# A change to a kernel

A Trainium2 kernel in Tile. Each change is traced through the code before it is run; then its result is given, and at the end why.

## The inputs

From the reference program:

~~~python
D_MODEL = 2048
BATCH = 1
SEQ = 512
DEPTH = 1
HEAD_DIM = 64
A_Q_HEADS = 12
A_KV_HEADS = 4
A_GROUP = A_Q_HEADS // A_KV_HEADS
WINDOW = 128
BLOCK = 128
B_HEADS = 12
C_HEADS = 4
C_HEAD_DIM = 128
MEM_TOKENS = 256
N_BRANCHES = 3
A_WIDTH = A_Q_HEADS * HEAD_DIM
A_KV_WIDTH = A_KV_HEADS * HEAD_DIM
B_WIDTH = B_HEADS * HEAD_DIM
C_WIDTH = C_HEADS * C_HEAD_DIM
EPS = 1e-6
NEG = -1e30
IN_SIZES = (A_WIDTH, A_KV_WIDTH, A_KV_WIDTH, A_WIDTH,
            B_WIDTH, B_WIDTH, B_WIDTH, B_WIDTH, B_HEADS,
            C_WIDTH, C_WIDTH,
            N_BRANCHES * D_MODEL)
IN_WIDTH = sum(IN_SIZES)
IN_OFFSETS = tuple(int(o) for o in np.cumsum(IN_SIZES)[:-1])
kernel_name = "hybrid_swa_fox_memory_gated_block"
_drawn_inputs = setup_inputs
def setup_inputs(seed: int = 0) -> dict:
    key = jax.random.key(seed)
    ks = jax.random.split(key, 20)
    f32 = jnp.float32
    nrm = lambda k, shape: jax.random.normal(k, shape, f32)
    return {
        "x": nrm(ks[0], (BATCH, SEQ, D_MODEL)),
        "mem": nrm(ks[1], (BATCH, MEM_TOKENS, D_MODEL)),
        "norm_gain": 1.0 + 0.02 * nrm(ks[2], (DEPTH, D_MODEL)),
        "mem_norm_gain": 1.0 + 0.02 * nrm(ks[3], (DEPTH, D_MODEL)),
        "w_in": nrm(ks[4], (DEPTH, D_MODEL, IN_WIDTH)) * D_MODEL ** -0.5,
        "b_forget": 3.0 + 0.5 * nrm(ks[5], (DEPTH, B_HEADS)),
        "q_gain_a": 1.0 + 0.02 * nrm(ks[6], (DEPTH, HEAD_DIM)),
        "k_gain_a": 1.0 + 0.02 * nrm(ks[7], (DEPTH, HEAD_DIM)),
        "sinks_a": 0.5 * nrm(ks[8], (DEPTH, A_Q_HEADS)),
        "q_gain_b": 1.0 + 0.02 * nrm(ks[9], (DEPTH, HEAD_DIM)),
        "k_gain_b": 1.0 + 0.02 * nrm(ks[10], (DEPTH, HEAD_DIM)),
        "q_gain_c": 1.0 + 0.02 * nrm(ks[11], (DEPTH, C_HEAD_DIM)),
        "k_gain_c": 1.0 + 0.02 * nrm(ks[12], (DEPTH, C_HEAD_DIM)),
        "w_mem_kv": nrm(ks[13], (DEPTH, D_MODEL, 2 * C_WIDTH)) * D_MODEL ** -0.5,
        "w_branch_a": nrm(ks[14], (DEPTH, A_WIDTH, D_MODEL)) * A_WIDTH ** -0.5,
        "w_branch_b": nrm(ks[15], (DEPTH, B_WIDTH, D_MODEL)) * B_WIDTH ** -0.5,
        "w_branch_c": nrm(ks[16], (DEPTH, C_WIDTH, D_MODEL)) * C_WIDTH ** -0.5,
        "w_out": nrm(ks[17], (DEPTH, D_MODEL, D_MODEL)) * D_MODEL ** -0.5,
    }
def setup_inputs(seed=0):
    import zlib
    import numpy as np
    out = dict(_drawn_inputs(seed))
    spreads = {}
    factors = {'norm_gain': 8.0,
     'mem_norm_gain': 8.0,
     'b_forget': 2.972,
     'q_gain_a': 8.0,
     'k_gain_a': 8.0,
     'sinks_a': 200.0,
     'q_gain_b': 8.0,
     'k_gain_b': 8.0,
     'q_gain_c': 8.0,
     'k_gain_c': 8.0}
    for name, (base, spread) in spreads.items():
        noise = np.random.default_rng([zlib.crc32(name.encode()), seed]).standard_normal(out[name].shape)
        drawn = base * np.exp(spread * noise) if base else spread * noise
        out[name] = __import__('jax').numpy.asarray(drawn.astype(out[name].dtype))
    for name, factor in factors.items():
        out[name] = (out[name] * factor).astype(out[name].dtype)
    return out
~~~

## The kernel

This version passes the check below. Parts that the changes do not touch are left out, as marked.

~~~python
import heapq
import itertools
from contextlib import ExitStack
import numpy as np
import concourse.bass as bass
import concourse.tile as tile
from concourse import mybir
from concourse._compat import with_exitstack
from concourse.masks import make_identity
F32 = mybir.dt.float32
F32R = mybir.dt.float32r
AF = mybir.ActivationFunctionType
ALU = mybir.AluOpType
AX = mybir.AxisListType
PSUM = bass.MemoryType.PSUM
P = 128
D = 2048
S = 512
M = 256
KT = D // P
NT = S // P
# ... lines 22 to 25 left out
QC, ZC, GATE = 5132, 5644, 6156
UK = 2
# ... lines 28 to 30 left out
BASES_C = (10, 18, 26, 34)
STEPS_B = (-11, -8, -4, -2, 0, 1, 1.5, 2.5, 3, 5, 12, 12.5, 14, 15.5)
STEPS_A = (-6, -5, 0, -1.5, 6.5, 8, 11)
STEPS_C = (-7, -5, 0.5, 1, 6.5, 8, 11)
@with_exitstack
def tile_hybrid_block(ctx, tc, xT, x, memT, mem, ng, mng, w_in, b_forget, gqa, gka, sinks, gqb, gkb, gqc, gkc,
                      w_mem, w_a, w_b, w_c, w_out, relm, out):
    nc = tc.nc
    ve, ac, po, pe, sy = nc.vector, nc.scalar, nc.gpsimd, nc.tensor, nc.sync
# ... lines 40 to 46 stand in the diff
    ident = cp.tile([P, P], F32, name="ident")
# ... lines 48 to 58 stand in the diff
    mngt = cp.tile([P, KT], F32, name="mngt")
    ac.dma_start(out=ngt, in_=ng)
    gains = {}
    mhalf = cp.tile([P, 8], F32, name="mhalf")
    po.memset(mhalf, -0.5)
    ac.activation(relt[:, :8], mhalf, AF.Exp)
    def late_constants():
        sy.dma_start(out=mngt, in_=mng)
        sy.dma_start(out=bfor, in_=b_forget.partition_broadcast(P))
        sy.dma_start(out=nsink, in_=sinks.partition_broadcast(P))
        later(20, lambda: po.tensor_scalar(nsink, nsink, -1.0, None, op0=ALU.mult))
        sy.dma_start(out=relt, in_=relm)
# ... lines 71 to 83 left out
    rstd, rstd2, mrstd = rstds[:, 0:NT], rstds[:, NT:2 * NT], rstds[:, 2 * NT:2 * NT + 2]
    cq = cp.tile([P, NT, 12], F32, name="cq")
    cdram = nc.dram_tensor("c_rows", (12, S), F32, kind="Internal").ap()
    ysd = {n: nc.dram_tensor(f"ys_{n}", (k * P, S), F32, kind="Internal").ap() for n, k in (("A", 6), ("B", 6), ("C", 4))}
    gdr = [nc.dram_tensor(f"gates_{i}", (S, D), F32, kind="Internal").ap() for i in range(3)]
# ... lines 89 to 91 left out
    clock = [0.0]
    def at_slot(t, f):
        heapq.heappush(agenda, (t, next(seq), f))
    def later(dt, f):
        at_slot(clock[0] + dt, f)
# ... lines 97 to 102 left out
    def flush():
        assert not chains
        while agenda:
            heapq.heappop(agenda)[2]()
    chains, chain_end = [], [0.0]
# ... lines 108 to 129 left out
    def w_tile(which, dtype=F32R):
# ... lines 131 to 133 left out
        raw = w_tile("a", F32)
# ... lines 135 to 145 left out
        res = []
# ... lines 147 to 149 left out
            def low(i=i, hi=hi, lo=lo):
                ve.tensor_sub(lo[:, :n], raw[:, i, :n], f32(hi[:, :n]))
# ... lines 152 to 158 left out
        return ps.tile([P, 512], F32, tag="pj", bufs=4, name=name)
# ... lines 160 to 165 left out
        def add(self, name, segs, kind, act, nkt, evac, pre=None):
            banks = {}
            nu = nkt if kind == "mem" else nkt // UK
            for u in range(nu):
                self.units.append((name, segs, kind, act, evac, pre, u, nu, banks))
# ... lines 171 to 234 left out
    st = Stream()
    def act_x(u):
        return ah[u], al[u]
    tok = tc.tile_pool(name="tok", bufs=1)
    tokp = tok.__enter__()
    early = tc.tile_pool(name="early", bufs=1)
# ... lines 241 to 249 left out
        raw, h, l = w_tile("a", F32), w_tile("b"), w_tile("c")
        t = earlyp.tile([P, UK, S], F32, tag="xraw", bufs=3, name="xraw0")
        res = []
# ... lines 253 to 268 left out
        sy.dma_start(out=t, in_=xT[u * UK * P:(u + 1) * UK * P, :].rearrange("(k p) n -> p k n", p=P))
# ... lines 270 to 297 left out
        ss = earlyp.tile([P, 2, 2], F32, name="ss_m")
# ... lines 299 to 302 left out
        def finish():
            v = earlyp.tile([P, 2], F32, name="v_m")
            ve.tensor_tensor(v, ss[:, :, 0], ss[:, :, 1], op=ALU.add)
            ve.tensor_scalar(v, v, 1.0 / D, EPS, op0=ALU.mult, op1=ALU.add)
            power(mrstd, v, 2)
# ... lines 308 to 311 left out
        return tokp.tile([P, NT, n], F32, tag=tag, bufs=bufs, name=name)
    def normalise(t, nh, hd, name, wait, bare=None):
        n = nh * hd
        r = cp.tile([P, 3, 8], F32, tag="nr", bufs=4, name=f"nr_{name}")
        ss, v, rs = (r[:, i, :nh] for i in range(3))
# ... lines 317 to 329 left out
        later(wait, square)
        later(wait + 3, scale)
    toks = {}
    klt, kcnt = [], [0]
    def evac_qk(key, tag, n, hd, bufs, scale=rstd, nt=NT, after=None, wait=0.5):
        nh = n // hd
        state = {}
        def f(b, pb, c0=0):
            if after is not None:
                after(b, pb)
            if b == 0:
                state["t"] = tokp.tile([P, nt, n], F32, tag=tag, bufs=bufs, name=f"t_{key}")
            t = state["t"]
            if scale is None:
                ac.copy(t[:, b, :], pb[:, c0:c0 + n])
            else:
                ac.activation(t[:, b, :], pb[:, c0:c0 + n], AF.Copy, scale=scale[:, b:b + 1])
            normalise(t[:, b, :], nh, hd, f"{key}{b}", wait, b if scale is None else None)
            if b == nt - 1:
                toks[key] = t
        return f
    def evac_v(key, nh):
        state = {}
        def f(b, pb, c0=0):
            if b == 0:
                state["v"] = tokp.tile([P, NT, nh, P], F32R, tag="V", bufs=1, name=f"V_{key}")
            v = state["v"]
            n = nh * 64
            src = pb[:, c0:c0 + n].rearrange("p (h d) -> p h d", d=64)
            ac.activation(v[:, b, :, 0:64], src, AF.Copy, scale=rstd[:, b:b + 1])
            ve.scalar_tensor_tensor(out=v[:, b, :, 64:128], in0=src, scalar=rstd[:, b:b + 1],
                                    in1=f32(v[:, b, :, 0:64]), op0=ALU.mult, op1=ALU.subtract)
            if b == NT - 1:
                toks[key] = v
# ... lines 364 to 366 left out
        ve.scalar_tensor_tensor(out=fl[:, b, :], in0=pb[:, 384:396], scalar=rstd[:, b:b + 1], in1=bfor,
                                op0=ALU.mult, op1=ALU.add)
# ... lines 369 to 398 left out
        rows = earlyp.tile([12, S], F32, name="f_rows")
# ... lines 400 to 403 left out
        ve.tensor_tensor_scan(cr, rows, zero, 0.0, op0=ALU.add, op1=ALU.add)
        sy.dma_start(out=cdram, in_=cr)
# ... lines 406 to 415 left out
    at = Attn()
    def tbank(name):
        return ps.tile([P, 512], F32, tag="T", bufs=2, name=name)
    def sbank(name):
        return ps.tile([P, 512], F32, tag="S", bufs=2, name=name)
    def avbank(name):
        return ps.tile([P, 512], F32, tag="T", bufs=2, name=name)
# ... lines 423 to 427 left out
    def q_stack(tb, half, g, name, n=S):
        q = at.p.tile([P, S], F32R, tag="Q", bufs=3, name=name)
# ... lines 430 to 435 left out
        kh = at.p.tile([P, S], F32R, tag="KH", bufs=3, name=name)
# ... lines 437 to 446 left out
        def low():
            ve.tensor_tensor(dst_lo, src, f32(dst_hi), op=ALU.subtract)
            release("T")
        later(0.5, low)
    def pv_out(av, dst, half, name):
        def copy():
            tmp = tokp.tile([P, 512], F32, tag="sc", bufs=2, name=name)
            ac.copy(tmp[0:64, :], av[64:128, :])
            later(1, lambda: add(tmp))
        def add(tmp):
            ve.tensor_tensor(dst, av[0:64, :], tmp[0:64, :], op=ALU.add)
            release("T")
# ... lines 459 to 496 left out
                s["hi"] = at.p.tile([P, 1280], F32R, tag="PH", bufs=1, name=f"phB{h}")
                s["lo"] = at.p.tile([P, 1280], F32R, tag="PL", bufs=1, name=f"plB{h}")
# ... lines 499 to 526 left out
    def head_A(h, kv):
# ... lines 528 to 531 left out
                bi = s["bi"] = at.p.tile([P, S], F32, tag="bias", bufs=2, name=f"biA{h}")
                po.tensor_scalar(bi[:, :256], relt, -float(slopes[h]), None, op0=ALU.mult)
                p = at.p.tile([P, 1280], F32, tag="P", bufs=2, name=f"pA{h}")
# ... lines 535 to 550 left out
        def s2(g):
            pv = s["p"]
            if g == 0:
                s["hi"] = at.p.tile([P, 1280], F32R, tag="PH", bufs=1, name=f"phA{h}")
                s["lo"] = at.p.tile([P, 1280], F32R, tag="PL", bufs=1, name=f"plA{h}")
# ... lines 556 to 565 left out
        def s3():
            q, kh, kl, v, hv = kv()
            av = avbank(f"avA{h}")
# ... lines 569 to 574 left out
        def done():
# ... lines 576 to 579 left out
    def head_C(h, kv):
        s = {}
        def s1(pr):
            qh, ql, kh, kl, vh, vl = kv()
            if pr == 0:
                p = at.p.tile([P, 1280], F32, tag="P", bufs=2, name=f"pC{h}")
# ... lines 586 to 597 left out
            for i in (2 * pr, 2 * pr + 1):
                later(0.5, lambda i=i: ac.activation(pv[:, i, :], sb[:, i % 2, :], AF.Exp, bias=nm[:, i % 2:i % 2 + 1],
                                                     scale=1.0, accum_out=den[:, i:i + 1]))
                later(2, lambda i=i: scaled(pv[:, i, :], den, i))
        def s2(j):
            pv = s["p"]
            if j == 0:
                s["hi"] = at.p.tile([P, 1280], F32R, tag="PH", bufs=1, name=f"phC{h}")
                s["lo"] = at.p.tile([P, 1280], F32R, tag="PL", bufs=1, name=f"plC{h}")
# ... lines 607 to 609 left out
            split(s["hi"][:, j * S:(j + 1) * S], s["lo"][:, j * S:(j + 1) * S], tb)
        def s3():
            qh, ql, kh, kl, vh, vl = kv()
            av = avbank(f"avC{h}")
            c = slice(h * P, (h + 1) * P)
            n = 0
            for j in range(2):
                ph, pl = s["hi"][:, j * S:(j + 1) * S], s["lo"][:, j * S:(j + 1) * S]
                for a, m in ((vh[:, j, c], ph), (vh[:, j, c], pl), (vl[:, j, c], ph)):
# ... lines 619 to 631 stand in the diff
        o = STEPS_C
        return [(o[2], ["P"], lambda: s1(0)), (o[3], [], lambda: (s1(1), done())), (o[4], ["T", "PT"], lambda: s2(0)),
                (o[5], ["T"], lambda: (s2(1), release("P"))), (o[6], ["T"], lambda: (s3(), release("PT")))]
    def plan(bases, heads):
        t0 = clock[0]
        for base, steps in zip(bases, heads, strict=True):
            Chain(t0 + base, steps)
    def heads_B(part):
        cache = {}
        def prep(pr, which):
            if which == "q":
                cb = at.p.tile([P, 2, S], F32, tag="cb", bufs=2, name=f"cb{part}{pr}")
# ... lines 644 to 647 left out
            src = toks[f"{which}B{part}"]
# ... lines 649 to 652 left out
        def mk(hl):
# ... lines 654 to 656 left out
            pre = [(STEPS_B[0], ["T", "Q", "Q", "cb"], lambda: prep(hl // 2, "q")),
# ... lines 658 to 660 left out
    def heads_A():
        qc_, kc_ = {}, {}
        def prep_q(h):
            part, pr = h // 6, (h % 6) // 2
# ... lines 665 to 667 left out
        def prep_k(g):
            tk = heads_T(toks["kA"], (g // 2) * P, NT, f"tkA{g}")
            kc_[g] = k_stack(tk, g % 2, gains["ka"], f"kA{g}")
            later(1, lambda: release("T"))
        def mk(h):
# ... lines 673 to 675 left out
            pre = [(STEPS_A[0], ["T", "Q", "Q"], lambda: prep_q(h))] if h % 2 == 0 else []
# ... lines 677 to 679 left out
    def heads_C():
# ... lines 681 to 683 left out
            qh = at.p.tile([P, S], F32R, tag="Q", bufs=3, name=f"qhC{h}")
            ql = at.p.tile([P, S], F32R, tag="Q", bufs=3, name=f"qlC{h}")
# ... lines 686 to 690 left out
        def prep_k(h):
            tk = heads_T(toks["mk"], h * P, 2, f"tkC{h}")
            kh = at.p.tile([P, S], F32R, tag="KH", bufs=3, name=f"khC{h}")
            kl = at.p.tile([P, S], F32R, tag="KH", bufs=3, name=f"klC{h}")
# ... lines 695 to 699 left out
        def mk(h):
# ... lines 701 to 704 left out
    def two(f, g, split_at):
        def e(b, pb):
            f(b, pb, 0)
            g(b, pb, split_at)
        return e
    def b_chunks(part):
        c = part * 384
        st.add(f"qB{part}", [(w_in, QB + c, 384)], "tok", act_x, KT,
               evac_qk(f"qB{part}", "tq", 384, 64, 2, **({} if part else {"scale": None, "wait": 12})),
# ... lines 714 to 721 left out
    for part in range(2):
        st.add(f"qA{part}", [(w_in, QA + part * 384, 384)], "tok", act_x, KT, evac_qk(f"qA{part}", "tq", 384, 64, 2))
    st.add("kvA", [(w_in, KA, 512)], "tok", act_x, KT, two(evac_qk("kA", "tk", 256, 64, 1), evac_v("vA", 4), 256))
    n_p3 = len(st.units)
    mact = {}
    def load_m(k0):
        if k0 == 0:
            mem_acts(0)
        if k0 % 2 == 1 and k0 + 1 < KT:
            mem_acts((k0 + 1) // 2)
    def mem_acts(u):
# ... lines 733 to 740 stand in the diff
            ac.activation(h[:, k, :], tv[:, k, :], AF.Copy, scale=g)
            later(0.5, lambda: ve.scalar_tensor_tensor(out=l[:, k, :], in0=tv[:, k, :], scalar=g, in1=f32(h[:, k, :]),
                                                       op0=ALU.mult, op1=ALU.subtract))
        for k in range(UK):
            if u == 0:
# ... lines 746 to 752 stand in the diff
            ev_mk(b, pb)
# ... lines 754 to 760 stand in the diff
                                op0=ALU.mult, op1=ALU.subtract)
# ... lines 762 to 877 stand in the diff
                self.done[what] += 1
# ... lines 879 to 886 stand in the diff
    def raw_tile():
        wcnt[0] += 1
        return gp[0].tile([P, 4, 512], F32, tag="raw", bufs=3, name=f"rawl{wcnt[0]}")
    def halves():
        n = wcnt[0]
        return ((w_tile("a"), w_tile("c")), (w_tile("b"), gp[0].tile([P, 2, 512], F32R, tag="wd", bufs=2, name=f"wd{n}")))
    def mm(count, *args, **kw):
        pe.matmul(*args, **kw)
        count[0] += 1
        if count[0] % 3 == 0:
            tick()
    class Product:
        def __init__(self, dram, c, u, second, banks, done, pre=None):
            self.dram, self.c, self.u, self.second, self.banks, self.done, self.pre = dram, c, u, second, banks, done, pre
        def load(self):
            w, c, k = self.dram, self.c, 2 * self.u * P
            if self.pre is not None:
# ... lines 904 to 1008 stand in the diff
    n_gates = len(late.units)
    BR = (("B", w_b, 3, 1, 0), ("A", w_a, 3, 0, 3), ("C", w_c, 2, 2, 6))
    y_split = {}
    y_acc = {}
    def plan_ys():
        def one(br, p, q):
            xs = source(p, ysd[br], f"y{br}")
            def two():
                h = cp.tile([P, UK, S], F32R, tag=f"ah{q}", name=f"ysh{q}")
                l = cp.tile([P, UK, S], F32R, tag=f"al{q}", name=f"ysl{q}")
                parts(h, l, xs, 1)
                y_split[q] = (h, l)
            later(3, two)
        n = 0
        for br, w, npair, gi, base in BR:
            for p in range(npair):
                later(2.5 * n, lambda br=br, p=p, q=base + p: one(br, p, q))
                n += 1
    ucnt = [0]
    class Branch:
        def __init__(self, cg, bi, p, banks, g):
            self.cg, self.bi, self.p, self.banks, self.g = cg, bi, p, banks, g
        def load(self):
            br, w, npair, gi, base = BR[self.bi]
            self.raw = raw_tile()
            sy.dma_start(out=self.raw[:, 0:2, :],
                         in_=w[self.p * 2 * P:(self.p + 1) * 2 * P, self.cg * 512:(self.cg + 1) * 512]
# ... lines 1036 to 1044 stand in the diff
                    t = r_tile(f"g{br}")
                    sy.dma_start(out=t, in_=gdr[gi][i * 2 * P:(i + 1) * 2 * P, self.cg * 512:(self.cg + 1) * 512]
                                 .rearrange("(b p) n -> p b n", p=P))
                    self.g[2 * i], self.g[2 * i + 1] = t[:, 0, :], t[:, 1, :]
        def run(self):
            br, w, npair, gi, base = BR[self.bi]
# ... lines 1051 to 1060 stand in the diff
                c = slice(b * P, (b + 1) * P)
                for k in range(2):
                    for i, (x, wt) in enumerate(((xh, self.hi), (xl, self.hi), (xh, self.lo))):
                        mm(count, self.banks[b], x[:, k, c], wt[:, k, :], start=(first and k == 0 and i == 0),
                           stop=(last and k == 1 and i == 2))
# ... lines 1066 to 1077 stand in the diff
            y = y_acc[b]
# ... lines 1079 to 1097 stand in the diff
            def out():
# ... lines 1099 to 1112 stand in the diff
            for p in range(npair):
                late.units.append(Branch(cg, bi, p, banks, g))
    n_branch = len(late.units)
# ... lines 1116 to 1125 stand in the diff
        for k in range(lo, hi):
            st.run(k)
    manual = tc.manual_schedule(engines={mybir.EngineType.PE, mybir.EngineType.DVE, mybir.EngineType.Activation, mybir.EngineType.Pool})
    manual.__enter__()
    wz = earlyp.tile([P, S], F32R, name="wz")
    ve.memset(rstdb, 0.0)
    ve.tensor_copy(wz, rstdb)
    wb = tbank("warm_up")
    for _ in range(5):
        pe.matmul(wb, wz[:, :P], wz, start=True, stop=True)
    st.load(1)
# ... lines 1137 to 1141 left out
    run(8, n_p1)
    early.__exit__(None, None, None)
    atp = tc.tile_pool(name="at", bufs=1)
    at.p = atp.__enter__()
    for e in range(2):
        kt = at.p.tile([P, S], F32R, name=f"kl{e}", tag=f"kl{e}")
        po.memset(f32(kt[64:128, :]), 0.0)
        klt.append(kt)
    plan(BASES_B[0], heads_B(0))
    run(n_p1, n_p2)
# ... lines 1152 to 1175 stand in the diff
def kernel(**inputs):
    import concourse.bacc as bacc
    from concourse.bass_utils import run_bass_kernel_spmd
    def layer(n):
        return np.asarray(inputs[n])[0]
    xi, mi = layer("x"), layer("mem")
    rel = np.arange(P)[:, None] + P - np.arange(2 * P)[None, :]
    relm = np.where((rel >= 0) & (rel < P), rel, 1e33).astype(np.float32)
    vals = {
        "xT": xi.T, "x": xi, "memT": mi.T, "mem": mi,
        "ng": layer("norm_gain").reshape(KT, P).T, "mng": layer("mem_norm_gain").reshape(KT, P).T,
# ... lines 1187 to 1195 left out
    for n in _NAMES:
        a = np.ascontiguousarray(vals[n])
        arrays[f"in_{n}_dram"] = a
        args[n] = nc.dram_tensor(f"in_{n}_dram", a.shape, mybir.dt.from_np(a.dtype), kind="ExternalInput").ap()
# ... lines 1200 to 1204 left out
~~~

## The check

Each version is built for the chip and then run in the instruction-level simulator with its race detector on. The run must end, and the outputs must be finite and agree with the reference within bounds. A version can fail by a data race, a semaphore race, a deadlock, NaN or inf, wrong values, a read of memory that it has not written, or a refusal by the build. The simulator fills memory that was never written with NaN and refuses most reads of bytes that still belong to an earlier tile. Tile gives a tile its slot at its first write; tiles of one tag take their slots in the order in which the code first writes them, while other ready work may be reordered; a deadlock over slots is found when the kernel is built.

## Change 1, to the kernel above

~~~diff
--- before.py
+++ after.py
@@ -40,7 +40,8 @@
     cp = ctx.enter_context(tc.tile_pool(name="cp", bufs=1))
     yp = ctx.enter_context(tc.tile_pool(name="yp", bufs=1))
     wp = ctx.enter_context(tc.tile_pool(name="wp", bufs=2))
-    ps = ctx.enter_context(tc.tile_pool(name="ps", bufs=1, space=PSUM))
+    psp = tc.tile_pool(name="ps", bufs=1, space=PSUM)
+    ps = psp.__enter__()
     def f32(ap):
         return ap.bitcast(F32)
     cp.tile([P, 96], F32, name="lead")
@@ -48,11 +49,13 @@
     make_identity(nc, ident)
     ah = [cp.tile([P, UK, S], F32R, name=f"ah{i}", tag=f"ah{i}") for i in range(KT // UK)]
     al = [cp.tile([P, UK, S], F32R, name=f"al{i}", tag=f"al{i}") for i in range(KT // UK)]
-    def y_pair(n, name):
-        return yp.tile([P, 2, S], F32, tag=f"ys{n}", name=name)
-    ys = {br: [y_pair(n + i, f"ys{br}{i}") for i in range(k)] for br, n, k in (("B", 0, 3), ("A", 3, 3), ("C", 6, 2))}
+    def place(n, name, dtype=F32):
+        return yp.tile([P, 2, S], dtype, tag=f"ys{n}", name=name)
+    ys = {}
     def ysv(br, i):
-        return ys[br][i // 2][:, i % 2, :]
+        if (br, i // 2) not in ys:
+            ys[br, i // 2] = place({"B": 0, "A": 3, "C": 6}[br] + i // 2, f"ys{br}{i // 2}")
+        return ys[br, i // 2][:, i % 2, :]
     rstdb = cp.tile([P, S], F32, name="rstdb")
     relt = cp.tile([P, 256], F32, name="relt")
     ngt = cp.tile([P, KT], F32, name="ngt")
@@ -619,13 +622,7 @@
                     pe.matmul(av, a, m, start=(n == 0), stop=(n == 5))
                     n += 1
             y = ysv("C", h)
-            if ("C", h - h % 2) in ahead:
-                def mul():
-                    ve.tensor_tensor(y, av, y, op=ALU.mult)
-                    sy.dma_start(out=ysd["C"][h * P:(h + 1) * P, :], in_=y)
-                later(1, mul)
-            else:
-                later(1, lambda: ac.copy(y, av))
+            later(1, lambda: ac.copy(y, av))
             later(1, lambda: release("T"))
         def done():
             release("Q", "Q", "KH", "KH")
@@ -733,8 +730,8 @@
         t = tokp.tile([P, 512], F32, tag="sc", bufs=2, name=f"mraw{u}")
         tv = t.rearrange("p (k n) -> p k n", k=UK)
         sy.dma_start(out=tv, in_=memT[u * UK * P:(u + 1) * UK * P, :].rearrange("(k p) n -> p k n", p=P))
-        h = at.p.tile([P, S], F32R, tag="KH", bufs=3, name=f"mh{u}").rearrange("p (k n) -> p k n", k=UK)
-        l = at.p.tile([P, S], F32R, tag="Q", bufs=3, name=f"ml{u}").rearrange("p (k n) -> p k n", k=UK)
+        hl = place(6 + u % 2, f"mhl{u}", F32R)
+        h, l = (hl[:, i, :].rearrange("p (k n) -> p k n", k=UK) for i in range(2))
         mact[u] = (h, l)
         def part(k):
             g = mngt[:, u * UK + k:u * UK + k + 1]
@@ -746,7 +743,7 @@
                 part(k)
             else:
                 later(1 + 0.5 * k, lambda k=k: part(k))
-    ev_mk = evac_qk("mk", "tk", 512, 128, 1, scale=mrstd, nt=2, wait=3)
+    ev_mk = evac_qk("mk", "tkC", 512, 128, 1, scale=mrstd, nt=2, wait=3)
     mvs = {}
     def evac_m(b, pb):
         if b < 2:
@@ -754,7 +751,7 @@
             return
         t = b - 2
         if t == 0:
-            mvs["v"] = tokp.tile([P, 2, 2, 512], F32R, tag="V", bufs=1, name="V_C")
+            mvs["v"] = tokp.tile([P, 2, 2, 512], F32R, tag="VC", bufs=1, name="V_C")
         v = mvs["v"]
         ac.activation(v[:, 0, t, :], pb, AF.Copy, scale=mrstd[:, t:t + 1])
         ve.scalar_tensor_tensor(out=v[:, 1, t, :], in0=pb, scalar=mrstd[:, t:t + 1], in1=f32(v[:, 0, t, :]),
@@ -762,116 +759,109 @@
         if t == 1:
             toks["mv"] = (v[:, 0], v[:, 1])
     ev_c = [evac_qk(f"qC{i}", "tq", 256, 128, 2) for i in range(2)]
-    zorder = (("B", 0), ("B", 2), ("B", 4), ("C", 0), ("A", 0), ("A", 2), ("A", 4), ("C", 2))
+    zorder = (("B", 0), ("B", 2), ("B", 4), ("A", 0), ("A", 2), ("A", 4), ("C", 0), ("C", 2))
     zcol = {"A": ZA, "B": ZB, "C": ZC}
-    ahead = {("C", 0)}
     def evac_z(c):
-        state, fin, mul = {}, [], []
+        state, mul = {}, []
         def f(b, pb):
             br, i = zorder[2 * c + b // 2]
             e = b % 2
-            y = ys[br][i // 2]
+            ysv(br, i)
+            y = ys[br, i // 2]
             if e == 0:
-                state[b] = (at.p.tile([P, 2, S], F32, tag="cb", bufs=2, name=f"z{br}{i}") if c < 3
-                            else y_pair(b // 2, f"z{br}{i}"))
+                state[b] = (at.p.tile([P, 2, S], F32, tag="cb", bufs=2, name=f"z{br}{i}") if c < 2
+                            else place(b // 2, f"z{br}{i}"))
             z = state[b - e]
-            pre = (br, i) in ahead
-            ve.tensor_tensor(y[:, e, :] if pre else z[:, e, :], pb, rstdb, op=ALU.mult)
+            ve.tensor_tensor(z[:, e, :], pb, rstdb, op=ALU.mult)
             if e == 0:
                 return
-            if not pre:
-                later(0.5, lambda: ve.tensor_tensor(y, y, z, op=ALU.mult))
-            fin.append(lambda: ac.activation(z, y if pre else z, AF.Sigmoid))
+            later(0.5, lambda: ve.tensor_tensor(y, y, z, op=ALU.mult))
             def last():
                 ve.tensor_tensor(y, y, z, op=ALU.mult)
-                if not pre:
-                    sy.dma_start(out=ysd[br][i * P:(i + 2) * P, :].rearrange("(k p) n -> p k n", p=P), in_=y)
-            mul.append(last)
+                sy.dma_start(out=ysd[br][i * P:(i + 2) * P, :].rearrange("(k p) n -> p k n", p=P), in_=y)
+            mul.append((z, last))
             if b == 3:
-                later(1, lambda: [g() for g in fin])
-                later(4, mul[0])
-                later(5, mul[1])
+                later(1, lambda: [ac.activation(z, z, AF.Sigmoid) for z, _ in mul])
+                later(4, mul[0][1])
+                later(5, mul[1][1])
         return f
     def add_z(c):
         segs = [(w_in, zcol[br] + i * P, 2 * P) for br, i in zorder[2 * c:2 * c + 2]]
         st.add(f"z{c}", segs, "chan", act_x, KT, evac_z(c))
     add_z(0)
-    add_z(1)
+    st.add("mem", [(w_mem, 0, 512)], "mem", lambda u: tuple(a[:, u % UK:u % UK + 1, :] for a in mact[u // UK]), KT,
+           evac_m, load_m)
     st.add("qC", [(w_in, QC, 512)], "tok", act_x, KT, two(ev_c[0], ev_c[1], 256))
     n_p4 = len(st.units)
-    st.add("mem", [(w_mem, 0, 512)], "mem", lambda u: tuple(a[:, u % UK:u % UK + 1, :] for a in mact[u // UK]), KT,
-           evac_m, load_m)
-    n_pm = len(st.units)
-    for c in range(2, 4):
+    for c in range(1, 4):
         add_z(c)
     n_p5 = len(st.units)
     gp = []
     NP = KT // 2
-    b_hi, b_lo = {}, {}
-    a_hi, a_lo = {}, {}
-    FIRST = (("M4", 2, 1), ("M7", 1, 2), ("M1", 0, 3))
-    SECOND = (("M2", 3, 1), ("M3", 0, 2), ("M6", 1, 0), ("M5", 2, 3))
-    GOES = {"M1": ((0, 0, 1), (1, 1, 1)), "M4": ((0, 0, 1), (1, 0, 1)), "M7": ((0, 0, 1),), "M2": ((1, 0, 1), (1, 1, -1)),
-            "M3": ((0, 1, 1), (1, 1, 1)), "M5": ((0, 0, -1), (0, 1, 1)), "M6": ((1, 1, 1),)}
+    ax, ay = {}, {}
+    FIRST = (("P1", 0, 0), ("P5", 1, 1), ("P6", 2, 3), ("P4", 3, 2))
+    SECOND = (("P2", 1, 0), ("P7", 0, 2), ("P3", 2, 1))
     def tiles_of(t):
         return slice(t * P, (t + 1) * P), slice(2 * P + t * P, 2 * P + (t + 1) * P)
     ring = {"xs": 0, "R": 0}
-    def xs_tile(name, places=(3, 4)):
+    def xs_tile(name):
         ring["xs"] += 1
-        return y_pair(places[ring["xs"] % len(places)], f"{name}_{ring['xs']}")
+        return place(3 + ring["xs"] % 2, f"{name}_{ring['xs']}")
     def r_tile(name):
         ring["R"] += 1
-        return y_pair((0, 1, 2, 6)[ring["R"] % 4], f"{name}_{ring['R']}")
-    def source(u, dram, name, *places):
-        xs = xs_tile(name, *places)
+        return place((0, 1, 2, 6)[ring["R"] % 4], f"{name}_{ring['R']}")
+    def fetch_x(xs, u, dram):
         sy.dma_start(out=xs, in_=dram[u * 2 * P:(u + 1) * 2 * P, :].rearrange("(k p) n -> p k n", p=P))
+    def source(u, dram, name):
+        xs = xs_tile(name)
+        fetch_x(xs, u, dram)
         return xs
     def blocks(xs):
         return xs.rearrange("p k (t n) -> p (k t) n", t=2)
     def parts(hi, lo, src, dt=0.5):
         ac.copy(hi, src)
         later(dt, lambda: ve.tensor_tensor(lo, src, f32(hi), op=ALU.subtract))
-    def b_tiles(u, name):
-        b_hi[u] = gp[0].tile([P, 3, 256], F32R, tag=f"bh{u}", name=f"bh{name}{u}")
-        b_lo[u] = gp[0].tile([P, 3, 256], F32R, tag=f"bl{u}", name=f"bl{name}{u}")
-        return b_hi[u], b_lo[u]
-    def a_tiles(u, name):
-        a_hi[u] = cp.tile([P, 4, 256], F32R, tag=f"ah{u}", name=f"ch{name}{u}")
-        a_lo[u] = cp.tile([P, 4, 256], F32R, tag=f"al{u}", name=f"cl{name}{u}")
-        return a_hi[u], a_lo[u]
-    def combine_first(u, xs, name):
-        b = blocks(xs)
-        h, l = b_tiles(u, name)
-        parts(h[:, 2, :], l[:, 2, :], b[:, 3, :])
-        po.tensor_tensor(b[:, 0:3:2, :], b[:, 0:3:2, :], b[:, 3:4, :].to_broadcast([P, 2, 256]), op=ALU.subtract)
-        later(0.5, lambda: parts(h[:, 0:2, :], l[:, 0:2, :], b[:, 0:3:2, :]))
-    def combine_second(u, xs, name):
-        b = blocks(xs)
-        h, l = a_tiles(u, name)
-        po.tensor_tensor(b[:, 3, :], b[:, 1, :], b[:, 3, :], op=ALU.subtract)
-        po.tensor_tensor(b[:, 1:3, :], b[:, 1:3, :], b[:, 0:1, :].to_broadcast([P, 2, 256]), op=ALU.subtract)
-        later(1, lambda: parts(h, l, b, 1))
-    def combine_both(u, xs, name):
-        b = blocks(xs)
-        bh, bl = b_tiles(u, name)
-        h, l = a_tiles(u, name)
-        def one():
-            po.tensor_tensor(b[:, 0:3, :], b[:, 0:3, :], b[:, 3:4, :].to_broadcast([P, 3, 256]), op=ALU.subtract)
-        def two():
-            parts(bh[:, 0:2, :], bl[:, 0:2, :], b[:, 0:3:2, :])
-            parts(h[:, 3, :], l[:, 3, :], b[:, 1, :])
-        def three():
-            po.tensor_tensor(b[:, 1:3, :], b[:, 1:3, :], b[:, 0:1, :].to_broadcast([P, 2, 256]), op=ALU.subtract)
-        parts(h[:, 0, :], l[:, 0, :], b[:, 0, :])
-        parts(bh[:, 2, :], bl[:, 2, :], b[:, 3, :])
-        later(0.5, one)
-        later(2, two)
-        later(3, three)
-        later(4, lambda: parts(h[:, 1:3, :], l[:, 1:3, :], b[:, 1:3, :]))
+    def x_tiles(u, name):
+        ax[u] = tuple(cp.tile([P, 4, 256], F32R, tag=f"a{p}{u}", name=f"x{p}{name}{u}") for p in "hl")
+        return ax[u]
+    def y_tiles(u, name):
+        ay[u] = tuple(gp[0].tile([P, 3, 256], F32R, tag=f"b{p}{u}", name=f"y{p}{name}{u}") for p in "hl")
+        return ay[u]
+    def add(out, a, b):
+        ve.tensor_tensor(out, a, b, op=ALU.add)
+    def sub(out, a, b):
+        ve.tensor_tensor(out, a, b, op=ALU.subtract)
+    def combine_x(u, xs, name):
+        a, b, c, d = (blocks(xs)[:, i, :] for i in range(4))
+        add(b, b, d)
+        sub(c, b, a)
+        parts(*x_tiles(u, name), blocks(xs), 1)
+    def combine_y(u, xs, name):
+        a, b, c, d = (blocks(xs)[:, i, :] for i in range(4))
+        add(d, b, d)
+        sub(d, d, a)
+        sub(d, c, d)
+        sub(b, a, b)
+        parts(*y_tiles(u, name), blocks(xs)[:, 1:4, :], 1)
+    def combine_both(u, xs, s, name, dx):
+        bl = blocks(xs)
+        a, b, c, d = (bl[:, i, :] for i in range(4))
+        add(s[:, 0, :], b, d)
+        sub(s[:, 1, :], s[:, 0, :], a)
+        sub(b, a, b)
+        def first():
+            h, l = x_tiles(u, name)
+            parts(h[:, 0:4:3, :], l[:, 0:4:3, :], bl[:, 0:4:3, :])
+            parts(h[:, 1:3, :], l[:, 1:3, :], s, 1)
+            later(1, second)
+        def second():
+            sub(d, c, s[:, 1, :])
+            parts(*y_tiles(u, name), bl[:, 1:4, :])
+        later(dx, first)
     class Late:
         def __init__(self):
             self.units = []
-            self.done = {"load": 0, "sums": 0, "split": 0}
+            self.done = {"load": 0, "sums": 0, "early": 0, "split": 0}
         def step(self, what, i):
             while self.done[what] <= min(i, len(self.units) - 1):
                 getattr(self.units[self.done[what]], what)()
@@ -879,8 +869,9 @@
         def run(self, lo, hi):
             for i in range(lo, hi):
                 self.step("load", i + 3)
-                self.step("sums", i + 2)
                 self.step("split", i + 1)
+                later(0.5, lambda: self.step("sums", i + 2))
+                later(2, lambda: self.step("early", i + 2))
                 self.units[i].run()
     late = Late()
     wcnt = [0]
@@ -904,105 +895,126 @@
                 self.pre(self.u)
             self.raw = raw = raw_tile()
             if self.second:
-                sy.dma_start(out=raw[:, 1:3, :], in_=w[k:k + P, c:c + 1024].rearrange("p (a n) -> p a n", a=2))
-                sy.dma_start(out=raw[:, 3, :], in_=w[k + P:k + 2 * P, c + 512:c + 1024])
+                sy.dma_start(out=raw[:, 0:2, :], in_=w[k + P:k + 2 * P, c:c + 1024].rearrange("p (a n) -> p a n", a=2))
+                sy.dma_start(out=raw[:, 2, :], in_=w[k:k + P, c + 512:c + 1024])
             else:
-                sy.dma_start(out=raw[:, 0:3:2, :], in_=w[k + P:k + 2 * P, c:c + 1024].rearrange("p (a n) -> p a n", a=2))
-                sy.dma_start(out=raw[:, 1, :], in_=w[k:k + P, c:c + 512])
+                sy.dma_start(out=raw[:, 0:2, :], in_=w[k:k + P, c:c + 1024].rearrange("p (a n) -> p a n", a=2))
+                sy.dma_start(out=raw[:, 2:4, :], in_=w[k + P:k + 2 * P, c:c + 1024].rearrange("p (a n) -> p a n", a=2))
         def sums(self):
-            raw = self.raw
+            b = [self.raw[:, i, :] for i in range(4)]
             if self.second:
-                po.tensor_tensor(raw[:, 0:3:2, :], raw[:, 1:3, :], raw[:, 2:4, :], op=ALU.add)
+                sub(b[2], b[1], b[2])
             else:
-                ve.tensor_tensor(raw[:, 3, :], raw[:, 1, :], raw[:, 2, :], op=ALU.subtract)
-                po.tensor_tensor(raw[:, 1:3, :], raw[:, 1:3, :], raw[:, 0:1, :].to_broadcast([P, 2, 512]), op=ALU.add)
+                sub(b[1], b[1], b[0])
+                sub(b[3], b[3], b[1])
+                sub(b[2], b[3], b[2])
+            self.w, self.halves = {}, []
+        def half(self, n):
+            hi, lo = halves()[n]
+            some = sorted(wa for m, xa, wa in (SECOND if self.second else FIRST)[2 * n:2 * n + 2])
+            k = len(some)
+            src = self.raw[:, some[0]:some[-1] + 1:max(some[-1] - some[0], 1), :]
+            ac.copy(hi[:, :k, :], src)
+            for i, wa in enumerate(some):
+                self.w[wa] = (hi[:, i, :], lo[:, i, :])
+            return lambda: ve.tensor_tensor(lo[:, :k, :], src, f32(hi[:, :k, :]), op=ALU.subtract)
+        def early(self):
+            self.low = self.half(0)
         def split(self):
-            self.w = {}
-            order = SECOND if self.second else FIRST
-            for n, (hi, lo) in enumerate(halves()):
-                some = [wa for m, xa, wa in order[2 * n:2 * n + 2]]
-                step = some[-1] - some[0]
-                src = self.raw[:, some[0]:some[-1] + 1:step or 1, :]
-                k = len(some)
-                ac.copy(hi[:, :k, :], src)
-                later(0.5 + 0.5 * n, lambda hi=hi, lo=lo, src=src, k=k: ve.tensor_tensor(
-                    lo[:, :k, :], src, f32(hi[:, :k, :]), op=ALU.subtract))
-                for i, wa in enumerate(some):
-                    self.w[wa] = (hi[:, i, :], lo[:, i, :])
+            self.low()
+            later(1.5, self.half(1))
         def run(self):
             u = self.u
-            xh, xl = (a_hi[u], a_lo[u]) if self.second else (b_hi[u], b_lo[u])
+            xh, xl = ay[u] if self.second else ax[u]
             count = [0]
-            for m, xa, wa in (SECOND if self.second else FIRST):
+            for n, (m, xa, wa) in enumerate(SECOND if self.second else FIRST):
                 hi, lo = self.w[wa]
                 for t in range(2):
                     if u == 0:
-                        tag = {"M2": "T", "M1": "S", "M5": "S"}.get(m, "pj")
-                        self.banks[m, t] = ps.tile([P, 512], F32, tag=tag, bufs=4 if tag == "pj" else 2,
-                                                   name=f"{m}_{wcnt[0]}_{t}")
+                        tag = TAGS[(n + self.banks["turn"]) % 4]
+                        self.banks[m, t] = gp[1].tile([P, 512], F32, tag=tag, name=f"{m}_{wcnt[0]}_{t}")
                     o = self.banks[m, t]
                     c = slice(t * P, (t + 1) * P)
                     for i, (x, w) in enumerate(((xh, hi), (xl, hi), (xh, lo))):
                         mm(count, o, x[:, xa, c], w, start=(u == 0 and i == 0), stop=(u == NP - 1 and i == 2))
                     if u == NP - 1:
                         self.done(m, t, o)
-    def strassen(w, c, pre_first, finish, swap=False, seeds=None):
-        R, seen = {}, set()
-        def result(h, t):
-            if (h, t) not in R:
-                R[h, t] = r_tile("R")
-            return R[h, t]
-        def seed():
-            for t in range(2):
+    TAGS = ("b0", "b1", "b2", "b3")
+    turns = [2]
+    def strassen(w, c, finish, resid=None):
+        R, X = {}, {}
+        def ev(m, t, o):
+            if m == "P1":
                 for h in range(2):
-                    sy.dma_start(out=result(h, t), in_=seeds[tiles_of(t)[h], c:c + 1024].rearrange("p (a n) -> p a n", a=2))
-                    seen.update({(h, t, 0), (h, t, 1)})
-        def ev(m, t, o):
-            for h, col, sign in GOES[m]:
-                r = result(h, t)[:, col, :]
-                if (h, t, col) not in seen:
-                    seen.add((h, t, col))
-                    if sign > 0:
-                        ac.copy(r, o)
-                    else:
-                        ac.activation(r, o, AF.Copy, scale=-1.0)
-                else:
-                    ve.tensor_tensor(r, r, o, op=ALU.add if sign > 0 else ALU.subtract)
-            if m == ("M1" if swap else "M5"):
-                finish(t, R[0, t], R[1, t])
-        first, second = {}, {}
-        for g in ((True, False) if swap else (False, True)):
+                    R[h, t] = r_tile("R")
+                ac.copy(R[0, t][:, 0, :], o)
+                return
+            (c11, c12), (c21, c22) = (tuple(R[h, t][:, i, :] for i in range(2)) for h in range(2))
+            if m == "P5":
+                R["P5", t] = o
+            elif m == "P6":
+                add(c21, o, c11)
+                add(c12, R["P5", t], c21)
+            elif m == "P4":
+                sub(c21, c21, o)
+                if resid is not None:
+                    later(4 + 3 * t, lambda: add(c22, c12, X[1, t][:, 1, :]))
+                    later(5 + 3 * t, lambda: (add(R[0, t], R[0, t], X[0, t]), add(c21, c21, X[1, t][:, 0, :])))
+            elif m == "P2":
+                add(c11, o, c11)
+            elif m == "P7":
+                add(c22, o, c12 if resid is None else c22)
+                add(c21, o, c21)
+                finish(1, t, R[1, t])
+            else:
+                add(c12, o, c12)
+                finish(0, t, R[0, t])
+        def load_resid():
+            for n in range(4):
+                h, t = n % 2, n // 2
+                X[h, t] = place((5, 7, 3, 4)[n], f"res{c}_{n}")
+                sy.dma_start(out=X[h, t], in_=resid[tiles_of(t)[h], c:c + 1024].rearrange("p (a n) -> p a n", a=2))
+        banks = {"turn": turns[0]}
+        turns[0] += 3
+        for g in (False, True):
             for u in range(NP):
-                pre = None if g else pre_first
-                if seeds is not None and u == 4 and not g:
-                    def pre(u, f=pre):
-                        if f is not None:
-                            f(u)
-                        seed()
-                late.units.append(Product(w, c, u, g, second if g else first, ev, pre))
-    def plan_x():
-        def one(u):
-            xs = source(u, xT, "x", (3, 4, 6))
+                pre = None
+                if resid is not None and g and u == 0:
+                    def pre(u):
+                        load_resid()
+                late.units.append(Product(w, c, u, g, banks, ev, pre))
+    def plan_x(left):
+        def one(u, xs, s, free_at):
+            fetch_x(xs, u, xT)
             def norm():
                 for k in range(2):
                     ve.scalar_tensor_tensor(out=xs[:, k, :], in0=xs[:, k, :], scalar=ngt[:, 2 * u + k:2 * u + k + 1],
                                             in1=rstdb, op0=ALU.mult, op1=ALU.mult)
             later(3.5, norm)
-            later(4.5, lambda: combine_both(u, xs, "x"))
+            later(4, lambda: combine_both(u, xs, s, "x", max(0.5, free_at - clock[0])))
+        def low(u, at):
+            t = raw_tile()
+            one(u, t[:, 0:2, :], t[:, 2, :].rearrange("p (k n) -> p k n", k=2), at)
+        def high(u, at):
+            n = 2 if u % 2 else 4
+            one(u, place(n, f"xs{u}"), place(n + 1, f"ss{u}")[:, 0, :].rearrange("p (k n) -> p k n", k=2), at)
+        t0 = left - 32
+        freed = [clock[0] + t0 + 4.5 + 4 * u for u in range(NP)]
+        starts = [t0 - 13, t0 - 9, t0 - 5, t0 - 1, t0 + 8, t0 + 20, t0 + 24.5, t0 + 28.5]
         for u in range(NP):
-            later(3 * u, lambda u=u: one(u))
-        for dt, what, i in ((4, "load", 0), (5, "load", 1), (7, "load", 2), (8, "sums", 0), (10, "sums", 1)):
-            later(dt, lambda what=what, i=i: late.step(what, i))
+            later(max(0, starts[u]), lambda u=u: (low if u < 3 else high)(u, freed[u]))
+        for dt, what, i in ((17, "load", 0), (20, "load", 1), (23, "load", 2), (26, "sums", 0), (28, "early", 0), (29, "sums", 1)):
+            later(t0 + dt, lambda what=what, i=i: late.step(what, i))
+        later(left - 1.5, lambda: late.step("split", 0))
+        later(left - 0.5, lambda: late.step("early", 1))
     def gates(gi, cpair):
         c = cpair * 1024
-        def finish(t, r0, r1):
+        def finish(h, t, r):
             def fin():
-                for h, r in enumerate((r0, r1)):
-                    ac.activation(r, r, AF.Sigmoid)
-                    rows = tiles_of(t)[h]
-                    ac.dma_start(out=gdr[gi][rows, c:c + 1024].rearrange("p (a n) -> p a n", a=2), in_=r)
-            later(1.5, fin)
-        strassen(w_in, GATE + gi * D + c, None, finish, swap=len(late.units) == 10 * NP)
+                ac.activation(r, r, AF.Sigmoid)
+                ac.dma_start(out=gdr[gi][tiles_of(t)[h], c:c + 1024].rearrange("p (a n) -> p a n", a=2), in_=r)
+            later(1, fin)
+        strassen(w_in, GATE + gi * D + c, finish)
     for gi in (1, 0, 2):
         for cpair in range(2):
             gates(gi, cpair)
@@ -1036,9 +1048,11 @@
                          .rearrange("(k p) n -> p k n", p=P))
         def sums(self):
             pass
+        def early(self):
+            pass
         def split(self):
             br, w, npair, gi, base = BR[self.bi]
-            (self.hi, self.lo), _ = halves()
+            self.hi, self.lo = halves()[0]
             parts(self.hi, self.lo, self.raw[:, 0:2, :], 1)
             if self.p == 0:
                 for i in range(2):
@@ -1051,10 +1065,9 @@
             xh, xl = y_split[base + self.p]
             first, last = self.p == 0, self.p == npair - 1
             if first:
+                self.banks["tags"] = tags = TAGS[2 * (ucnt[0] % 2):][:2]
                 for b in range(4):
-                    tag = "pj" if ucnt[0] % 2 == 0 else ("T", "T", "S", "S")[b]
-                    self.banks[b] = ps.tile([P, 512], F32, tag=tag, bufs=4 if tag == "pj" else 2, name=f"u{br}{self.cg}_{b}")
-                self.banks["tag"] = "pj" if ucnt[0] % 2 == 0 else "T"
+                    self.banks[b] = gp[1].tile([P, 512], F32, tag=tags[b // 2], name=f"u{br}{self.cg}_{b}")
                 ucnt[0] += 1
             count = [0]
             for b in range(4):
@@ -1066,12 +1079,12 @@
                 if last:
                     self.evac(b)
             if self.cg == 3 and last and self.bi < 2:
-                plan_y(self.bi)
+                plan_y(range(3 * self.bi, 3 * self.bi + 3))
         def evac(self, b):
             o, g = self.banks[b], self.g[b]
             if self.bi == 0:
                 if b % 2 == 0:
-                    y_acc["t"] = y_pair(5 + b, f"y{self.cg}{b}")
+                    y_acc["t"] = place(5 + b, f"y{self.cg}{b}")
                 y_acc[b] = y_acc["t"][:, b % 2, :]
                 ve.tensor_tensor(y_acc[b], o, g, op=ALU.mult)
                 return
@@ -1079,19 +1092,19 @@
             ve.tensor_tensor(g, o, g, op=ALU.mult)
             (ve if self.bi == 2 else po).tensor_tensor(y, y, g, op=ALU.add)
             if self.bi == 2 and b == 3:
-                flip(self.cg, dict(y_acc), self.banks["tag"])
-    def plan_y(part):
+                flip(self.cg, dict(y_acc), self.banks["tags"])
+    def plan_y(us):
         def one(u):
             xs = source(u, ytd, "t")
-            later(2.5, lambda: combine_second(u, xs, "y"))
-        for n in range(3):
-            later(2.5 * n, lambda u=3 * part + n: one(u))
-    def flip(cg, y, tag):
+            later(2.5, lambda: combine_x(u, xs, "y"))
+        for n, u in enumerate(us):
+            later(2.5 * n, lambda u=u: one(u))
+    def flip(cg, y, tags):
         def pair(q):
             u = 2 * cg + q
             banks = []
             for j in range(2):
-                bank = ps.tile([P, 512], F32, tag=tag, bufs=4 if tag == "pj" else 2, name=f"yt{u}_{j}")
+                bank = gp[1].tile([P, 512], F32, tag=tags[q], name=f"yt{u}_{j}")
                 for b in range(4):
                     pe.transpose(bank[:, b * P:(b + 1) * P], y[b][:, (2 * q + j) * P:(2 * q + j + 1) * P], ident)
                 banks.append(bank)
@@ -1099,14 +1112,13 @@
                 xs = xs_tile(f"yT{u}")
                 for j in range(2):
                     ac.copy(xs[:, j, :], banks[j])
-                if cg == 3:
-                    combine_both(u, xs, "y")
-                    return
                 sy.dma_start(out=ytd[u * 2 * P:(u + 1) * 2 * P, :].rearrange("(k p) n -> p k n", p=P), in_=xs)
-                later(2, lambda: combine_first(u, xs, "y"))
+                later(1.5, lambda: combine_y(u, xs, "y"))
             later(0.5, out)
         later(1.5, lambda: pair(0))
-        later(4, lambda: pair(1))
+        later(4 if cg < 3 else 1.5, lambda: pair(1))
+        if cg == 3:
+            later(9, lambda: plan_y((6, 7)))
     for cg in range(4):
         for bi, (br, w, npair, gi, base) in enumerate(BR):
             banks, g = {}, {}
@@ -1116,10 +1128,9 @@
     def outputs(cpair):
         c = cpair * 1024
         cols = slice(c, c + 1024)
-        def finish(t, r0, r1):
-            for h, r in enumerate((r0, r1)):
-                (ac if h else sy).dma_start(out=out[tiles_of(t)[h], cols].rearrange("p (a n) -> p a n", a=2), in_=r)
-        strassen(w_out, c, None, finish, seeds=x)
+        def finish(h, t, r):
+            (ac if h else sy).dma_start(out=out[tiles_of(t)[h], cols].rearrange("p (a n) -> p a n", a=2), in_=r)
+        strassen(w_out, c, finish, resid=x)
     for cpair in range(2):
         outputs(cpair)
     def run(lo, hi):
@@ -1152,24 +1163,26 @@
     plan(BASES_B[1], heads_B(1))
     run(n_p2, n_p3)
     plan(BASES_A, heads_A())
-    run(n_p3, n_pm)
+    run(n_p3, n_p4)
     plan(BASES_C, heads_C())
-    k = n_pm
-    while k < n_p5 and (chains or k < n_pm + 10 or clock[0] < chain_end[0] + 1.5):
+    k = n_p4
+    while k < n_p5 - 8 and (chains or k < n_p4 + 10 or clock[0] < chain_end[0] + 1.5):
         run(k, k + 1)
         k += 1
+    assert not chains
     atp.__exit__(None, None, None)
     tok.__exit__(None, None, None)
     with tc.tile_pool(name="gp", bufs=1) as pool:
         gp.append(pool)
-        plan_x()
-        run(k, n_p5 - 1)
-        later(1.5, lambda: late.step("split", 0))
-        run(n_p5 - 1, n_p5)
-        late.run(0, n_gates - 8)
-        plan_ys()
-        late.run(n_gates - 8, len(late.units))
-        flush()
+        plan_x(4 * (n_p5 - k))
+        run(k, n_p5)
+        psp.__exit__(None, None, None)
+        with tc.tile_pool(name="pl", bufs=2, space=PSUM) as pool:
+            gp.append(pool)
+            late.run(0, n_gates - 8)
+            plan_ys()
+            late.run(n_gates - 8, len(late.units))
+            flush()
         manual.__exit__(None, None, None)
 _NAMES = ["xT", "x", "memT", "mem", "ng", "mng", "w_in", "b_forget", "gqa", "gka", "sinks", "gqb", "gkb", "gqc", "gkc",
           "w_mem", "w_a", "w_b", "w_c", "w_out", "relm"]
~~~

### Trace

1. Inventory, hunk by hunk.
 - `ps` pool: opened by hand as `psp`, closed by hand.
 - `place`: any dtype on tags `ys0..ys7`; `ys` tiles are created lazily by `ysv`.
 - head_C: the pre-multiplied path goes, a plain copy remains.
 - mem_acts: h and l move from KH/Q to `ys6`/`ys7`.
 - mem evacuation: tags `tkC`, `VC` replace shared `tk`, `V`.
 - evac_z, zorder, unit order: z0, mem, qC, then z1..z3; `cb` for c<2, `ys0/1` for c>=2.
 - Products: P1..P7 in a Winograd form, with x_tiles, y_tiles, sums, half, early, split.
 - PSUM tags `b0..b3`, bufs 2, in the new pool `pl`.
 - strassen evacuation, residual tiles on `ys5,7,3,4`, plan_x, flip, plan_y, main sequence.

2. Algebra of the first operand. `blocks` gives a=(k0,t0), b=(k0,t1), c=(k1,t0), d=(k1,t1), so with tokens as rows A11=a, A21=b, A12=c, A22=d. combine_x leaves [a, b+d=S1, S1-a=S2, d]. combine_y leaves in blocks 1:4 [a-b=S3, c, c-S2=S4]. combine_both makes S1, S2 in `s`, S3 in b, and S4 in d only in `second`. `second` comes at +1, while the low part reading d was queued at +0.5, so d is read first. The indices agree with both tuples.

3. Algebra of the weights. First: raw 0,1 = W11,W12; raw 2,3 = W21,W22. `sub(b[1],b[1],b[0])`=T1, b3=W22-T1=T2, b2=T2-W21=T4. FIRST gives a·W11, S1·T1, S2·T2, d·T4. Second: raw 0,1 = W21,W22 and raw 2 = W12, then b2=W22-W12=T3. SECOND gives c·W21, S3·T3, S4·W22. All seven products are the right ones.

4. Sums at evacuation. P1→c11; P6: c21=P6+P1, c12=P5+c21; P4: c21-=P4; P2: c11+=P2; P7: c22=P7+c12 before P3 touches c12, c21+=P7; P3: c12+=P3. This equals the product. With the residual, c22=c12+X is queued at 4+3t and R[0,t]+=X at 5+3t, so c22 takes c12 without its residual; P7 then uses c22. X is set by `pre` on loading second u=0, three units ahead, thus before P4's last evacuation. Every PSUM add has one PSUM operand, so VectorE's single PSUM input holds.

5. `half` slices. First n=0: [0,1]; n=1: sorted [2,3], step 1. Second n=0: [0,2], slice 0:3:2; n=1: [1], `max(0,1)`=1, slice 1:2:1. Each half calls `halves()` again; tiles that are not written take no slot. A repeated `wd` name is possible, but at the tail of the list the old code also split several units with one `wcnt`; that ends it.

6. Banks. Tags 4 × bufs 2 = 8 banks of 2 KiB, the whole PSUM, hence the closing of `psp`. First strassen, turn 2: P1 b2, P5 b3, P6 b0, P4 b1, each with t=0,1. The second half at n=0,1,2 takes b2, b3, b0. Does P7 need P5's bank early? P5 is last read by `add(c12, R["P5", t], c21)` in P6's evacuation, written before P7's first matmul. Next turn 5: P1 b1 (P4's), P5 b2 (P2's), P6 b3 (P7's), P4 b0 (P3's): all evacuated earlier in code.

7. Could the last flip deadlock against the output product? Twelve branches: the last has ucnt 11, tags b2,b3. Outputs start at turn 2+18=20, so P1 b0, P5 b1, P6 b2, P4 b3, held for eight units. A flip pair at 4 would come after P6 took b2. The change uses `4 if cg < 3 else 1.5`, against 12 matmuls (P1, P5) before P6. With four ticks in those, at the four clock units per product unit that `4 * (n_p5 - k)` suggests, that is 2. The flip goes first; P6 then waits for ACT's copies, which depend only on work written earlier.

8. ah/al tags. plan_ys at n_gates-8 overwrites them when only the y-operand half of the last gate remains; `run` there uses `ay`. plan_y(0..2) follows B's last product, (3..5) A's, and (6,7) runs 9 after C's. u=6 of outputs runs about 24 after, and its operand is made at 9+2.5, its low at 12.5; u=7 at 14 and 15. ytd rows 6,7 are stored by the flip at 2.

9. plan_x slots. Low u=0..2 sit in the three raw slots; freed at t0+4.5, 8.5, 12.5, finished within 2; product loads come at t0+17, 20, 23. High: u=3 on ys2,3 (B4, A0: done in z1); u=4 at t0+8 on ys4,5, where z2's last multiply is at about t0+5; u=5 at 20 after u=3's end near 18.5; u=6 at 24.5 after 22.5; u=7 at 28.5 after 26.5. z3 keeps ys6,7 and ys0,1. No overlap found.

10. `cb` tiles of z1: multiply at +5 after n_p4+8, while the pool closes no sooner than n_p4+10. That covers it.

11. Weight halves. `early` of i+2 at +2 in run i reuses tag a of unit i, read by its first two products (12 matmuls). ACT waits on the PE for operands already issued, so no cycle arises. `low` of i+1 takes tag c from unit i-1, which has run.

12. mem on ys6/ys7. mem_acts(u) reuses the tile of u-2, read in units 2u-4 and 2u-3, and is called on loading 2u-1. With a lookahead of two units ACT waits on the unit then running, harmless; with three it could block weight copies the PE needs. Stream's lookahead is left out. ys6/7 have no other tile until head_C writes.

13. Readiness of A heads at z1, qC's `tq`, and the 12 KiB that `tkC` (4 KiB) and `VC` (8 KiB) add: z0+mem+qC takes about the span that z0+z1+qC took if a mem unit has half the matmuls, so qC's place in time is kept. BASES_A and the total space are left out; no sum can be formed.

14. Weighing. Products, signs, banks and slot times agree everywhere they can be checked. The riskiest new access is the last flip's banks beside P6, closed by `4 if cg < 3 else 1.5`. What remains is the unseen lookahead and space. The forecast is that the version passes.

Verdict before the run: it passes the check (chance of passing: 73 in 100).

### Result

The version passed the check. It also gave the right result on a Trainium2 chip.

## Why change 1 passed

A near version deadlocked:

~~~text
DeadlockException: Deadlock detected!
Tile res0_0_12812 (needed by I-12813, InstDMACopy from kernel.py::981) is waiting for a slot of tag 'ys5' of pool 'yp' (bufs=1); all of that tag's slots are held by y30_12254.
Tile res0_1_12814 (needed by I-12815, InstDMACopy from kernel.py::981) is waiting for a slot of tag 'ys7' of pool 'yp' (bufs=1); all of that tag's slots are held by y32_12269.
Tile yt7_0_12605 (needed by I-12606, InstMatmult from kernel.py::1115) is waiting for a slot of tag 'b3' of pool 'pl' (bufs=2); all of that tag's slots are held by P4_135_0_12590, P4_135_1_12601.
[cut]
~~~

From that version to this one:

~~~diff
--- before.py
+++ after.py
@@ -931,13 +931,11 @@
                 hi, lo = self.w[wa]
                 for t in range(2):
-                    if u == 0 and m != "P2":
+                    if u == 0:
                         tag = TAGS[(n + self.banks["turn"]) % 4]
                         self.banks[m, t] = gp[1].tile([P, 512], F32, tag=tag, name=f"{m}_{wcnt[0]}_{t}")
-                        if m == "P1":
-                            self.banks["P2", t] = self.banks[m, t]
                     o = self.banks[m, t]
                     c = slice(t * P, (t + 1) * P)
                     for i, (x, w) in enumerate(((xh, hi), (xl, hi), (xh, lo))):
-                        mm(count, o, x[:, xa, c], w, start=(u == 0 and i == 0 and m != "P2"), stop=(u == NP - 1 and i == 2))
+                        mm(count, o, x[:, xa, c], w, start=(u == 0 and i == 0), stop=(u == NP - 1 and i == 2))
                     if u == NP - 1:
                         self.done(m, t, o)
@@ -962,10 +960,7 @@
                 if resid is not None:
                     later(4 + 3 * t, lambda: add(c22, c12, X[1, t][:, 1, :]))
-                    later(5 + 3 * t, lambda: (add(c12, c12, X[0, t][:, 1, :]), add(c21, c21, X[1, t][:, 0, :])))
+                    later(5 + 3 * t, lambda: (add(R[0, t], R[0, t], X[0, t]), add(c21, c21, X[1, t][:, 0, :])))
             elif m == "P2":
-                if resid is None:
-                    ac.copy(c11, o)
-                else:
-                    add(c11, o, X[0, t][:, 0, :])
+                add(c11, o, c11)
             elif m == "P7":
                 add(c22, o, c12 if resid is None else c22)
@@ -982,5 +977,4 @@
         banks = {"turn": turns[0]}
         turns[0] += 3
-        first, second = banks, banks
         for g in (False, True):
             for u in range(NP):
@@ -1123,5 +1117,5 @@
             later(0.5, out)
         later(1.5, lambda: pair(0))
-        later(4, lambda: pair(1))
+        later(4 if cg < 3 else 1.5, lambda: pair(1))
         if cg == 3:
             later(9, lambda: plan_y((6, 7)))
~~~

The weak place is the last flip, whose transposes share PSUM tags with the first output product. Branch twelve has `ucnt` 11, so its tags are b2 and b3, and `tag=tags[q]` puts u=7 (`pair(1)`) on b3. That product starts at turn 20: P1 b0, P5 b1, P6 b2, P4 b3. P4 has two accumulators, t=0 and t=1, on the two slots of `bufs=2`, and keeps them from u=0 to its stop at u=7.

In the near version `later(4, lambda: pair(1))` comes after P4's first write. The message names that pair: `yt7_0_12605` waits for tag 'b3', held by `P4_135_0_12590` and `P4_135_1_12601`. The rest of the cycle is likely, the message being cut: `manual_schedule` lists PE, so P4's remaining matmuls come behind the blocked transpose, and x operand 7 needs the very rows that `pair(1)` stores. The res0 waits on ys5 and ys7, held by `y30` and `y32`, likely follow, since the transposes read the y tiles.

With `later(4 if cg < 3 else 1.5, lambda: pair(1))` both pairs are written before P6 and P4 take slots, and those then wait only for `ac.copy(xs[:, j, :], banks[j])`. The deciding rule is that a tag's slots go in written order and are held until release: the order comes from the check's description, and the message shows the holding at work. The other differing lines leave P4 on b3.

The trace in hindsight. Step 7 decided it: it named the line and its reason, a long-held bank. It has the wrong bank: "A flip pair at 4 would come after P6 took b2". `pair(1)` takes `tags[1]`, b3, and the holder is P4. P4 follows 18 matmuls (P1, P5, P6), six ticks, or 3 on the step's own scale: 4 is late, 1.5 early. Step 14 repeats "beside P6"; the near failure is beside P4. That scale was a guess, since `tick` is left out.

Steps 12 and 13 rested on left-out lines: Stream's lookahead, BASES_A and the space total. The pass settles these for the build and the simulator, and the chip run gave the right result.

To carry over. When deferred transposes share PSUM tags with accumulators held over many units, work out each one's tag and check that its first write precedes the accumulators' first write on that tag, above all where the accumulation needs what the transposes produce.
